# A change to a kernel

A Trainium2 kernel in raw Bass. Each change is traced through the code before it is run; then its result is given, and at the end why.

## The inputs

From the reference program:

~~~python
D_MODEL = 1024
BATCH = 1
SEQ = 2048
DEPTH = 1
DEC_BATCH = 8
DEC_SEQ = 4
PAST_LEN = 2048
PAGE_SIZE = 128
W_GROUP = D_MODEL // 4
D_MIX = 4 * W_GROUP
N_HEADS = 4
HEAD_DIM = W_GROUP // N_HEADS
N_IN_COLS = 9 * W_GROUP
CONV_A = 4
CONV_B = 3
RGLRU_C = 8.0
POOL_WINDOWS = (2, 4, 8, 16)
POOL_BUF = max(POOL_WINDOWS) - 1
POOL_GROUP = W_GROUP // len(POOL_WINDOWS)
D_FF = 4 * D_MODEL
Q_BLOCK = 128
SB_BIAS_INIT = -7.0
ALPHA = (2.0 * DEPTH) ** 0.25
BETA = (8.0 * DEPTH) ** -0.25
LN_EPS = 1e-5
kernel_name = "hybrid_parallel_heads_decode_step"
~~~

The reference program's inputs, by name, type and shape:

~~~text
x_prompt: float32 [1, 2048, 1024]
x_sample: float32 [8, 4, 1024]
cache_k: float32 [1, 160, 128, 4, 64]
cache_v: float32 [1, 160, 128, 4, 64]
state_rglru_h: float32 [1, 8, 256]
state_conv_a: float32 [1, 8, 3, 256]
state_conv_b: float32 [1, 8, 2, 256]
state_pool: float32 [1, 8, 15, 256]
page_table: int32 [8, 16]
ln_in_g: float32 [1024]
ln_in_b: float32 [1024]
w_in: float32 [1, 1024, 2304]
conv_a_w: float32 [1, 4, 256]
conv_a_b: float32 [1, 256]
lru_wa: float32 [1, 4, 64, 64]
lru_ba: float32 [1, 256]
lru_wx: float32 [1, 4, 64, 64]
lru_bx: float32 [1, 256]
lru_lambda: float32 [1, 256]
conv_b_w: float32 [1, 3, 256]
sb_bias: float32 [1, 4]
pool_w: float32 [1, 4, 64, 64]
pool_scale: float32 [1, 256]
w_out: float32 [1, 1024, 1024]
ln1_g: float32 [1, 1024]
ln1_b: float32 [1, 1024]
w_ff1: float32 [1, 1024, 4096]
w_ff2: float32 [1, 4096, 1024]
ln2_g: float32 [1, 1024]
ln2_b: float32 [1, 1024]
~~~

## The kernel

This version passes the check below. Parts that the changes do not touch are left out, as marked.

~~~python
from contextlib import ExitStack, contextmanager
import numpy as np
import concourse.bass as bass
from concourse import mybir
F32 = mybir.dt.float32
F32R = mybir.dt.float32r
I32 = mybir.dt.int32
ACT = mybir.ActivationFunctionType
ALU = mybir.AluOpType
P = 128
D = 1024
KT = D // P
SEQ = 2048
DECB, DECT = 8, 4
SMP = DECB * DECT
TOK = SEQ + SMP
BLK = 416
NB = TOK // BLK
ROW = 104
NR = BLK // ROW
NC_IN = 18
FT = 32
HF = FT // 2
NN = 8
# ... lines 25 to 35 left out
HD = 64
# ... lines 37 to 46 left out
EPS = 1e-5
# ... lines 48 to 50 left out
FAR = -1e30
XA, GA, XB, GB, GC, Q, K, V, XP = range(9)
ORDER = [(g, c) for g in (XA, GA, XB, GC, GB, XP, K, V, Q) for c in (0, 1)]
AT = {gc: n for n, gc in enumerate(ORDER)}
K0 = AT[K, 0]
# ... lines 56 to 63 stand in the diff
    return tile[:, a:a + DECB * (halo + DECT)].rearrange("p (b t) -> p b t", b=DECB)
def new_of(tile):
    return tile[:, SEQ:TOK].rearrange("p (b t) -> p b t", b=DECB)
def tile_of(t, k):
    return t[:, bass.ds(k, 1), :].rearrange("p o t -> p (o t)")
# ... lines 69 to 103 left out
SLOTS = N_UNITS + 4
SHARE = (50, 50, SLOTS - ALONE - 100)
SLOT_AT = {}
for _b, _n in enumerate(SHARE):
    for _j in range(_n):
# ... lines 109 to 114 stand in the diff
    return v, i, CHW if a < c else (i + 1) * P, a == c
def build(nc, x_all, w_all, pvec, lnp, rows2, gates_a, gates_x, poolw, sbh, sbr, masks, ident_d, ck, cv, ptab,
          st_h, st_a, st_b, st_p, y_out, kv_out, so_out):
    ctx = ExitStack()
    with ctx:
        def sb(name, shape, dt=F32, stack=ctx):
            return stack.enter_context(nc.sbuf_tensor(name, shape, dt))
        def sem(name):
            return ctx.enter_context(nc.semaphore(name))
        proj_d = nc.dram_tensor("proj_scratch", (NC_IN, P, TOK), F32, kind="Internal").ap()
        x1_d = nc.dram_tensor("x1_scratch", (KT, P, TOK), F32, kind="Internal").ap()
        y_d = nc.dram_tensor("mixed_scratch", (KT, P, TOK), F32, kind="Internal").ap()
# ... lines 127 to 129 left out
        PS = ctx.enter_context(nc.psum_tensor("PS", [P, 8, 512], F32))
        ident = sb("ident", [P, P])
        raw = sb("w_raw", [P, 2, KT * P])
        wh = sb("w_hi", [P, 2, KT * P], F32R)
        wl = sb("w_lo", [P, 2, KT * P], F32R)
        pv = sb("pv", [P, 2, NPV])
        ln_gb = sb("ln_gb", [P, 4, KT])
# ... lines 137 to 140 left out
        bn = sb("bn", [P, 4, 2, 6])
        mv = sb("mv", [P, 4, 2])
        var = sb("var", [P, 4])
        std = sb("std", [P, 4])
        rstd = sb("rstd", [P, 4])
        nmr = sb("nmr", [P, 4])
        gsel = sb("gsel", [P, 2, 3, P])
        lam = sb("lam", [P, 2, 8])
        so = sb("so", [P, 2, SO_N])
        ptb = sb("ptb", [1, DECB * NPG], I32)
        tri = sb("tri", [P, P])
# ... lines 152 to 165 stand in the diff
            MW = SEQ + BUFP + DECB * (BUFP + DECT)
            mx = [sb(f"mx{n}", [P, MW], F32, e2) for n in range(8)]
            qbd = sb("qbd", [P, 2368], F32, e2)
            kqs = sb("kqs", [P, 6, SMP], F32, e2)
            kpg = sb("kpg", [P, RING, 4, 2 * P], F32, e2)
# ... lines 171 to 175 left out
        with ExitStack() as e:
            whc = sb("w_hi_c", [P, KT * P], F32R, e)
            wlc = sb("w_lo_c", [P, KT * P], F32R, e)
            ah = sb("a_hi", [P, KT, BLK], F32R, e)
            al = sb("a_lo", [P, KT, BLK], F32R, e)
            hh = sb("h_hi", [P, KT, BLK], F32R, e)
            hl = sb("h_lo", [P, KT, BLK], F32R, e)
            acc = sb("mlp_sum", [P, KT, BLK], F32, e)
            xr = sb("x_residual", [P, KT, BLK], F32, e)
# ... lines 185 to 209 left out
                    ycs = sb("ycs", [P, 2, SMP], F32, e4)
        def w_hi(n):
            return wh[:, n % 3, :] if n % 3 < 2 else whc[:, :]
        def w_lo(n):
            return wl[:, n % 3, :] if n % 3 < 2 else wlc[:, :]
# ... lines 215 to 227 stand in the diff
        s_xc, s_gps, s_gev = sem("xc_made"), sem("gate_product_done"), sem("gate_evacuated")
        s_mxa, s_mxv = sem("mix_act_made"), sem("mix_dve_made")
        s_mst = [sem("ya_stored"), sem("yb_stored"), sem("yd_stored")]
        s_lam = sem("lambda_step")
        s_mfree = sem("mix_tiles_free")
# ... lines 233 to 257 left out
        s_xfa, s_xfd = sem("x_full_even_made"), sem("x_full_odd_made")
# ... lines 259 to 261 left out
        def wait_apart(eng, sem, value):
            eng.wait_ge(sem, value)
            eng.nop(nofuse=True)
        class Tally:
            def __init__(self, eng, sem):
                self.eng, self.sem, self.base, self.n = eng, sem, 0, 0
            def up(self, ins):
                ins.then_inc(self.sem, 1)
                self.n += 1
            def sync(self):
                wait_apart(self.eng, self.sem, self.base + self.n)
# ... lines 273 to 276 left out
            def loop(self, count, per):
                base, n = self.base, self.n
                with self.eng.Fori(0, count) as i:
                    self.base, self.n = base + n + i * per, 0
                    yield i
                    assert self.n == per, (self.n, per)
                self.base, self.n = base, n + count * per
        block = ctx.enter_context(nc.Block())
        @block.sync
        def _(sp):
            n_const = [0]
# ... lines 288 to 328 stand in the diff
                    sp.dma_start(kqs[:, 2 * n + c, :], src[t + c, :, SEQ:TOK]).then_inc(s_kqs, 16)
            sp.wait_ge(s_pt, 16)
            with sp.Fori(0, NPG // 4) as c:
                for b in range(DECB):
                    ids = [sp.value_load(ptb[0:1, bass.ds(c * 4 + (b * NPG + g), 1)], min_val=0, max_val=ck.shape[0] - 1)
                           for g in range(4)]
                    sp.wait_ge(s_ktr, c * DECB + (b + 1))
                    for g in range(4):
                        sp.dma_start(kpg[:, b % RING, g, :], ck[bass.ds(ids[g], 1)].rearrange("o p n -> p (o n)")).then_inc(
# ... lines 338 to 344 left out
            def load_weights(n):
                sp.wait_ge(s_wl, n + (NC_IN - 1))
                sp.dma_start(raw[:, n % 2, :], w_all[tile_at(n)]).then_inc(s_raw[n % 2], 16)
# ... lines 348 to 367 left out
            def load_v(v):
# ... lines 369 to 371 left out
                sp.dma_start(vst[:, :], kv_out[2 + h // 2, HD * (h % 2):HD * (h % 2) + HD, a * CHW:(a + 1) * CHW]).then_inc(s_vin2, 16)
# ... lines 373 to 384 left out
            def cols(b):
                return slice(b * BLK, (b + 1) * BLK)
            def load_x1(b):
                if b:
                    sp.wait_ge(s_fev, (b - 1) * FT + KT)
                sp.dma_start(xr[:, :, :], x1_d[:, :, cols(b)].rearrange("k p t -> p k t")).then_inc(s_x1in, 16)
            def load_y(b):
                if b:
                    sp.wait_ge(s_bt, NB * KT + b * KT)
                if b > 1:
                    sp.wait_ge(s_out, 16 * NR * (b - 1))
                for k in (0, 6):
                    w = 4 if k == 0 else 2
                    sp.dma_start(yin[:, k:k + w, :], y_d[k:k + w, :, cols(b)].rearrange("k p t -> p k t")).then_inc(s_yin, 16)
            def load_y_attention(b):
# ... lines 400 to 402 left out
                sp.dma_start(yin[:, 4:6, :], y_d[4:6, :, cols(b)].rearrange("k p t -> p k t")).then_inc(s_yin2, 16)
            def store_row(b, j):
                sp.wait_ge(s_row, b * NR + j + 1)
                sp.dma_start(y_out[b * BLK + j * ROW:b * BLK + (j + 1) * ROW], nat3[0:ROW, j, :]).then_inc(s_out, 16)
# ... lines 407 to 410 left out
            def sample_pages(m):
# ... lines 412 to 416 left out
                for g, page in enumerate(ids):
                    sp.dma_start(vpg[:, c, g, :], cv[bass.ds(page, 1)].rearrange("o p n -> p (o n)")).then_inc(s_vin[c], 16)
# ... lines 419 to 434 left out
            for n in range(N_STEPS):
# ... lines 436 to 451 left out
                if b == 3:
# ... lines 453 to 456 left out
                    if r == 44:
                        sp.wait_ge(s_yse, 4)
                        for c in range(2):
                            sp.dma_start(y_d[4 + c, :, SEQ:TOK], ycs[:, c, :]).then_inc(s_yst, 16)
            for j in range(NR):
                store_row(NB - 1, j)
# ... lines 463 to 500 stand in the diff
                pe.wait_ge(s_xc, 2 * c + (1 if what < 2 else 2))
                src = mx[2] if what < 2 else mx[5]
                for a in range(0, TOK, CHW):
                    w = min(CHW, TOK - a)
                    if mixed >= 2:
                        pe.wait_ge(s_gev, mixed - 1)
                    pe.matmul(PS[:, 6 + mixed % 2, 0:w], gsel[:, c, what, :], src[:, a:a + w], start=True, stop=True).then_inc(s_gps, 1)
# ... lines 508 to 510 left out
            def keys(c):
                for b in range(DECB + 1):
                    if b < DECB:
                        pe.wait_ge(s_kin[b % RING], c * (64 * DECB // RING) + 64 * (b // RING + 1))
                        pe.wait_ge(s_kte, c * DECB + (b + 1))
                        for h in range(2):
                            for g in range(4):
                                ins = pe.transpose(PS[:, 2 * (b % 2) + h, g * P:(g + 1) * P],
                                                   kpg[:, b % RING, g, h * P:(h + 1) * P], ident[:, :])
# ... lines 520 to 530 left out
            for c in range(2):
                pe.transpose(PS[0:SMP, 6 + c, 0:P], kqs[:, 4 + c, :], ident[:, :]).then_inc(s_vnt, 1)
            pe.wait_ge(s_qbd, 4)
            pe.sem_inc(s_ktr, RING)
            pe.sem_inc(s_kmm, 2)
            pe.sem_inc(s_sns, 1)
# ... lines 537 to 558 left out
            pe.transpose(PS[0:DECT, 5, 0:P], sS[:, PAST:PAST + DECT], ident[:, :]).then_inc(s_wtr, 1)
# ... lines 560 to 593 left out
            def weigh(v):
# ... lines 595 to 599 left out
                for j in range(4):
                    first = j * P if a == c else 0
# ... lines 602 to 644 left out
            def dense(n):
                kind, b, q, i = step_at(n)
                pe.wait_ge(s_wl, n + (NC_IN + 1))
# ... lines 648 to 652 left out
                for g, k in enumerate(order):
                    if i == 0:
                        if kind == "down":
                            pe.wait_ge(s_hl, b * FT + q * KT + k + 1)
                        elif kind == "up" and q == 0:
                            pe.wait_ge(s_xl, (NB + b) * KT + k + 1)
                        elif kind == "out" and g % 2 == 0:
                            pe.wait_ge(s_yl, b * 4 + g // 2 + 1)
                    w_h, w_l = w_hi(n)[:, k * P:(k + 1) * P], w_lo(n)[:, k * P:(k + 1) * P]
                    pe.matmul(out, w_h, mh_[:, k, :], start=(g == 0), stop=False)
                    pe.matmul(out, w_h, ml_[:, k, :], start=False, stop=False)
                    ins = pe.matmul(out, w_l, mh_[:, k, :], start=False, stop=(g == KT - 1))
# ... lines 665 to 667 left out
            def forward(src, e, j, lnb):
                for k in range(KT):
                    bank = 4 + 2 * (j % 2) + k // 4
                    ins = pe.transpose(PS[0:ROW, bank, (k % 4) * P:(k % 4 + 1) * P], src[:, k, j * ROW:(j + 1) * ROW], ident[:, :])
                ins.then_inc(s_ft, 1)
            def norm1_row(b, j):
                if j == 0:
                    pe.wait_ge(s_oev, (b + 1) * KT)
                if j >= 2:
                    pe.wait_ge(s_nat, NATB + b * NR + j - 1)
                forward(xr, 0, j, 0)
            def norm1_back(b, ks):
                for k in ks:
# ... lines 681 to 687 stand in the diff
                    ins.then_inc(s_bt, 1)
            def norm2_row(b, j):
                if j == 0:
                    pe.wait_ge(s_fev, (b + 1) * FT)
                if j >= 2:
                    pe.wait_ge(s_row, b * NR + j - 1)
# ... lines 694 to 696 left out
            for n in range(N_STEPS):
                b, r = divmod(n - KT, STEPS_B)
                if n == KT:
                    attention_paused(ALONE)
                    for j in range(NR):
                        norm1_row(0, j)
                    norm1_back(0, range(KT))
                if b >= 0:
# ... lines 705 to 715 left out
                    if b >= 1 and r == 8:
                        pe.wait_ge(s_row, b * NR)
                    if b == 3 and 8 <= r < 40:
                        sample_values(r - 8)
                if n in SLOT_AT:
                    attention(SLOT_AT[n])
                dense(n)
            for j in range(NR):
                norm2_row(NB - 1, j)
# ... lines 725 to 762 stand in the diff
                    w = min(CHW, TOK - a)
                    act.wait_ge(s_gps, n + 1)
                    act.activation(dst[:, a:a + w], PS[:, 6 + n % 2, 0:w], func, bias=bias, scale=scale).then_inc(s_gev, 1)
                    n += 1
                return n
            act.wait_ge(s_vnt, 2)
            for c in range(2):
                act.activation(vnat[:, c * P:(c + 1) * P], PS[0:SMP, 6 + c, 0:P], ACT.Copy).then_inc(s_vnat, 1)
            act.sem_inc(s_kte, 2)
            n = 0
            act.wait_ge(s_const, CONST_ALL)
            act.wait_ge(s_lam, 1)
            own.up(act.activation(lam[:, :, 1], lam[:, :, 0], ACT.Exp, scale=-1.0))
# ... lines 776 to 789 left out
            def pooled(c):
# ... lines 791 to 794 left out
                act.sem_inc(s_mxa, 1)
            def new_scores():
                act.wait_ge(s_zn, 1)
                act.activation(sS[:, PAST:PAST + DECT], PS[:, 5, 0:DECT], ACT.Sigmoid, bias=bias_h[:, NH:NH + 1], scale=HD ** -0.5)
                act.activation(nS[:, PAST:PAST + DECT], PS[:, 5, 0:DECT], ACT.Sigmoid, bias=nbias_h[:, NH:NH + 1],
                               scale=-HD ** -0.5).then_inc(s_sns, 1)
            def keys(c):
                for b in range(DECB):
                    act.wait_ge(s_ktr, c * DECB + (b + RING + 1))
                    act.wait_ge(s_kmm, c * DECB + (b + 1))
                    act.activation(kts[:, b % 2, :, :], PS[:, 2 * (b % 2):2 * (b % 2) + 2, :], ACT.Copy).then_inc(s_kte, 1)
# ... lines 806 to 808 left out
                act.activation(nS[:, own_c], PS[:, 4, :], ACT.Sigmoid, bias=nbias_h[:, NH:NH + 1], scale=-HD ** -0.5).then_inc(s_sns, 1)
# ... lines 810 to 817 left out
            for g in range(4):
                act.wait_ge(s_wtr, g + 1)
                act.activation(wtS[:, 4 * g:4 * g + 4, :].rearrange("p a b -> p (a b)"), PS[:, g, :], ACT.Copy).then_inc(s_wte, 1)
            act.wait_ge(s_wtr, 5)
            act.activation(wtN[:, :], PS[0:DECT, 5, 0:P], ACT.Copy).then_inc(s_wte, 1)
            pooled(1)
            def round_q(w):
# ... lines 825 to 827 left out
                act.activation(qs[:, w % 2, :], qst[:, :], ACT.Copy).then_inc(s_qhi, 1)
            def round_k(v):
# ... lines 830 to 832 left out
                act.activation(khl[:, v % 2, 0, :], kst[:, :], ACT.Copy).then_inc(s_khi, 1)
            def round_v(v):
# ... lines 835 to 837 left out
                act.activation(vhl[:, :, 0:HD], PS[:, 4, 0:4 * HD].rearrange("p (j d) -> p j d", d=HD), ACT.Copy).then_inc(s_vhi, 1)
            def sigmoids(t):
# ... lines 840 to 848 left out
                act.activation(nP[:, t % 6, 0:w], PS[:, 6, 0:w], ACT.Sigmoid, scale=-HD ** -0.5, bias=nbias_h[:, h:h + 1]).then_inc(s_sn, 1)
            def round_w(t):
# ... lines 851 to 855 left out
                act.activation(wth[:, 0:nj, i * P:(i + 1) * P], PS[:, 5 + 2 * (t % 2), 0:w].rearrange("p (j q) -> p j q", q=P),
                               ACT.Copy).then_inc(s_wth, 1)
            def low_part(w):
# ... lines 859 to 861 left out
                act.activation(ytm[:, :], PS[HD:P, 3, :], ACT.Copy).then_inc(s_ylow, 1)
# ... lines 863 to 875 left out
            def hi_ahead(n):
# ... lines 877 to 880 left out
                act.wait_ge(s_raw[n % 2], 16 * (NC_IN // 2 + 1 + n // 2))
                act.activation(w_hi(n), raw[:, n % 2, :], ACT.Copy).then_inc(s_wh, 1)
            def hidden(n):
# ... lines 884 to 888 left out
                act.activation(hf[:, f % 2, :], PS[:, n % 3, 0:BLK], ACT.Relu).then_inc(s_r, 1)
# ... lines 890 to 892 left out
                act.activation(hh[:, i, :], hf[:, f % 2, :], ACT.Copy).then_inc(s_hh, 1)
            def split_y(b, g):
# ... lines 895 to 901 left out
                act.activation(ah[:, k:k + 2, :], yin[:, k:k + 2, :], ACT.Copy).then_inc(s_yh, 1)
            def row_std(e):
                j = e % NR
                act.wait_ge(s_ve, NB + e + 1)
                act.activation(std[0:ROW, j:j + 1], var[0:ROW, j:j + 1], ACT.Sqrt).then_inc(s_std, 1)
            def row_norm(e, n1):
                j = e % NR
                act.wait_ge(s_nmr, NB + n1 + 1)
                bank = 4 + 2 * (j % 2)
                if j == 0:
                    act.wait_ge(s_yl, (n1 // NR + 1) * 4)
                norm(PS[0:ROW, bank:bank + 2, :].rearrange("p a b -> p (a b)"), nat3[0:ROW, j, :], j, j)
            def norm1_rows(b, js):
                e = NR * max(0, 2 * b - 1)
                for j in js:
                    row_std(e + j)
                for j in js:
                    row_norm(e + j, b * NR + j)
            def norm1_back(b, ks):
                for k in ks:
                    if k % 2 == 0:
# ... lines 923 to 931 stand in the diff
            round_q(0)
            round_k(0)
            for tau in range(ALONE):
                attention(tau)
            for g in range(4):
# ... lines 937 to 959 left out
                        norm1_back(b, (6, 7))
                    if b >= 1 and r in (1, 3, 5, 7):
                        norm2_std(b - 1, r // 2)
            for j in range(NR):
                norm2_std(NB - 1, j)
# ... lines 965 to 1020 stand in the diff
            def conv(dst, src, c, col, taps, halo, bias):
                ext = ext_of(src, halo)
                dst_s = dst[:, SEQ:TOK].rearrange("p (b t) -> p b t", b=DECB)
                for j in range(taps):
                    for d_, s_ in ((dst[:, 0:SEQ], src[:, j:j + SEQ]), (dst_s, ext[:, :, j:j + DECT])):
                        if j == 0:
                            own.up(dve.tensor_scalar(d_, s_, pv[:, c, col:col + 1], bias, ALU.mult, ALU.add))
                        else:
                            own.up(dve.scalar_tensor_tensor(out=d_, in0=s_, scalar=pv[:, c, col + j:col + j + 1], in1=d_,
                                                            op0=ALU.mult, op1=ALU.add))
                    own.sync()
            dve.wait_ge(s_const, CONST_ALL)
            op(dve.tensor_scalar(nbias_h[:, :], bias_h[:, :], -1.0, None, ALU.mult))
            L = lambda n: lam[:, :, n]
            lamv = pv[:, :, PLAM]
            op(dve.tensor_scalar(L(4), lamv, -1.0, None, ALU.mult))
            dve.tensor_tensor(L(0), lamv, L(4), ALU.max).then_inc(s_lam, 1)
            dve.wait_ge(s_act, 1)
            dve.tensor_scalar(L(2), L(1), 1.0, None, ALU.add).then_inc(s_lam, 1)
# ... lines 1040 to 1049 left out
            dve.tensor_scalar(L(7), L(5), RC / 2, None, ALU.mult).then_inc(s_lam, 1)
            op(dve.memset(qbd[:, :], 0.0))
            dve.wait_ge(s_kqs, 96)
            for h in range(NH):
                rows = slice(HD * (h % 2), HD * (h % 2) + HD)
                a = (h // 2) * P + h * DECT
                dst = qbd[rows, a:a + DECB * 272].rearrange("p (b s) -> p b s", s=272)[:, :, 0:DECT]
                dve.tensor_copy(dst, kqs[rows, h // 2, :].rearrange("p (b t) -> p b t", b=DECB)).then_inc(s_qbd, 1)
            def sample_weights():
# ... lines 1059 to 1066 left out
                dve.tensor_tensor(sS[:, :], sS[:, :], pS[:, 1:W + 1], ALU.mult).then_inc(s_ws, 1)
            for c in range(2):
# ... lines 1069 to 1071 left out
                dve.sem_inc(s_xc, 1)
# ... lines 1073 to 1093 left out
                dve.tensor_tensor(T(6), T(6), T(1), ALU.mult).then_inc(s_mxv, 1)
                dve.wait_ge(s_mxv, 2 * c + 1)
                dve.sem_inc(s_mfree, 1)
# ... lines 1097 to 1107 left out
                dve.tensor_tensor(T(4), T(4), T(2), ALU.mult).then_inc(s_mxv, 1)
                dve.wait_ge(s_mxv, 2 * c + 2)
                dve.sem_inc(s_mfree, 1)
# ... lines 1111 to 1143 left out
                dve.sem_inc(s_xc, 1)
                dve.sem_inc(s_mfree, 1)
            def round_q(w):
                dve.wait_ge(s_qhi, w + 1)
                dve.tensor_tensor(qs[HD:P, w % 2, :], qst[HD:P, :], qs[HD:P, w % 2, :].bitcast(F32), ALU.subtract).then_inc(s_qlo, 1)
            def round_k(v):
                dve.wait_ge(s_khi, v + 1)
                dve.tensor_tensor(khl[:, v % 2, 1, :], kst[:, :], khl[:, v % 2, 0, :].bitcast(F32), ALU.subtract).then_inc(s_klo, 1)
            def round_v(v):
                dve.wait_ge(s_vhi, v + 1)
                dve.tensor_tensor(vhl[:, :, HD:P], PS[:, 4, 0:4 * HD].rearrange("p (j d) -> p j d", d=HD), vhl[:, :, 0:HD].bitcast(F32),
                                  ALU.subtract).then_inc(s_vlo, 1)
# ... lines 1156 to 1162 left out
            def mult(t):
# ... lines 1164 to 1190 left out
            def lo_ahead(n):
                if n >= N_STEPS:
                    return
                dve.wait_ge(s_wh, n + (NC_IN + 1))
                dve.tensor_tensor(w_lo(n), raw[:, n % 2, :], w_hi(n).bitcast(F32), ALU.subtract).then_inc(s_wl, 1)
            def result(n):
# ... lines 1197 to 1199 left out
                if kind == "out":
                    if o == 0:
                        dve.wait_ge(s_x1in, 16 * (b + 1))
                    dve.scalar_tensor_tensor(out=xr[:, o, :], in0=xr[:, o, :], scalar=ALPHA, in1=ps, op0=ALU.mult,
                                             op1=ALU.add).then_inc(s_oev, 1)
                elif q == 0:
                    if o == 0 and b:
                        dve.wait_ge(s_ft, NR * (2 * b + 1))
                    dve.scalar_tensor_tensor(out=acc[:, o, :], in0=xr[:, o, :], scalar=ALPHA, in1=ps, op0=ALU.mult,
                                             op1=ALU.add).then_inc(s_fev, 1)
                else:
                    dve.tensor_tensor(acc[:, o, :], acc[:, o, :], ps, ALU.add).then_inc(s_fev, 1)
            def hidden_lo(n):
# ... lines 1213 to 1215 left out
                dve.tensor_tensor(hl[:, i, :], hf[:, f % 2, :], hh[:, i, :].bitcast(F32), ALU.subtract).then_inc(s_hl, 1)
            def split_y(b, g):
                k = KORD[2 * g]
                dve.wait_ge(s_yh, b * 4 + g + 1)
                dve.tensor_tensor(al[:, k:k + 2, :], yin[:, k:k + 2, :], ah[:, k:k + 2, :].bitcast(F32), ALU.subtract).then_inc(s_yl, 1)
            def row_var(e):
# ... lines 1222 to 1228 left out
                dve.tensor_scalar(var[0:ROW, j:j + 1], mv[0:ROW, j, 1:2], EPS, None, ALU.add).then_inc(s_ve, 1)
            def row_rstd(e):
                j = e % NR
                dve.wait_ge(s_std, NB + e + 1)
                op(dve.reciprocal(rstd[0:ROW, j:j + 1], std[0:ROW, j:j + 1]))
            def norm1_rows(b, js):
# ... lines 1235 to 1237 left out
                for j in js:
                    row_rstd(e + j)
                    dve.scalar_tensor_tensor(out=nmr[0:ROW, j:j + 1], in0=mv[0:ROW, j, 0:1], scalar=-1.0,
                                             in1=rstd[0:ROW, j:j + 1], op0=ALU.mult, op1=ALU.mult).then_inc(s_nmr, 1)
            def norm1_back(b, ks):
                for k in ks:
                    if k % 2:
                        dve.wait_ge(s_bt, (NB + b) * KT + k + 1)
                        dve.tensor_scalar(xr[:, k, :], PS[:, 4 + k % 4, 0:BLK], ln_gb[:, 2, k:k + 1], ln_gb[:, 3, k:k + 1],
                                          ALU.mult, ALU.add).then_inc(s_xfd, 1)
                for k in ks:
                    dve.wait_ge(s_xh, (NB + b) * KT + k + 1)
                    dve.tensor_tensor(al[:, k, :], xr[:, k, :], ah[:, k, :].bitcast(F32), ALU.subtract).then_inc(s_xl, 1)
            def norm2_row(b, j):
# ... lines 1252 to 1260 left out
                dve.scalar_tensor_tensor(out=row, in0=row, scalar=rstd[0:ROW, j:j + 1], in1=gb2[0:ROW, 1, :], op0=ALU.mult,
                                         op1=ALU.add).then_inc(s_row, 1)
            def sample_result():
                dve.wait_ge(s_vnuse, DECB)
                for h in range(NH):
                    rows = slice(HD * (h % 2), HD * (h % 2) + HD)
                    src = PS[rows, 3, 64 * (h // 2):64 * (h // 2) + DECB * 8].rearrange("p (b s) -> p b s", s=8)
                    src = src[:, :, DECT * (h % 2):DECT * (h % 2) + DECT]
                    dve.tensor_copy(ycs[rows, h // 2, :].rearrange("p (b t) -> p b t", b=DECB), src).then_inc(s_yse, 1)
# ... lines 1270 to 1309 left out
            for j in range(NR):
                norm2_row(NB - 1, j)
        @block.gpsimd
        def _(pool):
            own = Tally(pool, s_pool)
# ... lines 1315 to 1322 stand in the diff
                for dst, t in ((mx[0][:, BUFA:BUFA + SEQ], XA), (mx[1][:, 0:SEQ], GA)):
                    pool.dma_start(dst, proj_d[AT[t, c], :, 0:SEQ]).then_inc(s_mld[0], 16)
                pool.dma_start(ext_of(mx[0], BUFA)[:, :, BUFA:], new_of(proj_d[AT[XA, c]])).then_inc(s_mld[0], 16)
                pool.dma_start(ext_of(mx[0], BUFA)[:, :, 0:BUFA], st_a[c]).then_inc(s_mld[0], 16)
                pool.dma_start(mx[1][:, SEQ:TOK], proj_d[AT[GA, c], :, SEQ:TOK]).then_inc(s_mld[0], 16)
                pool.dma_start(hs[:, c, :], st_h[c]).then_inc(s_mld[0], 16)
                pool.wait_ge(s_mxv, 2 * c + 1)
                pool.dma_start(y_d[0 + c], mx[6][:, 0:TOK]).then_inc(s_mst[0], 16)
                pool.wait_ge(s_mfree, 3 * c + 1)
                pool.dma_start(mx[0][:, 0:TOK], proj_d[AT[XB, c]]).then_inc(s_mld[1], 16)
                pool.dma_start(mx[1][:, 0:TOK], proj_d[AT[GC, c]]).then_inc(s_mld[1], 16)
                pool.dma_start(mx[2][:, 0:TOK], proj_d[AT[GB, c]]).then_inc(s_mld[1], 16)
                pool.dma_start(ext_of(mx[3], BUFB)[:, :, 0:BUFB], st_b[c]).then_inc(s_mld[1], 16)
                pool.wait_ge(s_mxv, 2 * c + 2)
                pool.dma_start(y_d[2 + c], mx[4][:, 0:TOK]).then_inc(s_mst[1], 16)
                pool.wait_ge(s_mfree, 3 * c + 2)
                pool.dma_start(mx[0][:, BUFP:BUFP + SEQ], proj_d[AT[XP, c], :, 0:SEQ]).then_inc(s_mld[2], 16)
                pool.dma_start(ext_of(mx[0], BUFP)[:, :, BUFP:], new_of(proj_d[AT[XP, c]])).then_inc(s_mld[2], 16)
                pool.dma_start(ext_of(mx[0], BUFP)[:, :, 0:BUFP], st_p[c]).then_inc(s_mld[2], 16)
                pool.wait_ge(s_mxa, c + 1)
                pool.dma_start(y_d[6 + c], mx[6][:, 0:TOK]).then_inc(s_mst[2], 16)
# ... lines 1344 to 1361 left out
def kernel(**inputs):
# ... lines 1363 to 1370 left out
    w_all = np.concatenate([w_in, w_o, w_1[:NN]] + iteration)
# ... lines 1372 to 1418 left out
~~~

## The check

Each version is built for the chip and then run in the instruction-level simulator with its race detector on. The run must end, and the outputs must be finite and agree with the reference within bounds. A version can fail by a data race, a semaphore race, a deadlock, NaN or inf, wrong values, a read of memory that it has not written, or a refusal by the build. The simulator fills memory that was never written with NaN and refuses most reads of bytes that still belong to an earlier tile.

## Change 1, to the kernel above

~~~diff
--- before.py
+++ after.py
@@ -56,8 +56,8 @@
 PCW, PCB, PBA, PBX, PLAM, PBW, PSC, PINV, NPV = 0, 4, 5, 6, 7, 8, 11, 12, 13
 SO_H, SO_A, SO_B, SO_P = 0, 1 + DECB, 1 + DECB + BUFA * (1 + DECB), 1 + DECB + (BUFA + BUFB) * (1 + DECB)
 SO_N = (1 + DECB) * (1 + BUFA + BUFB + BUFP)
-NAT0 = NR
-NATB = NAT0 + NR * NB
+NATB = NR * NB
+XFB = NB * KT // 2
 CONST_ALL = 16 * 18
 def ext_of(tile, halo):
     a = SEQ + halo
@@ -109,6 +109,15 @@
         SLOT_AT[base_of(_b) + 8 + _j] = ALONE + sum(SHARE[:_b]) + _j
 KORD = (0, 1, 2, 3, 6, 7, 4, 5)
 NEED = (4, 8, 12, 16, 16)
+GRP = 4
+P_STEPS = [(p, b) for b in range(NB) for p in range(GRP)] + [(p, b) for p in range(GRP, NC_IN) for b in range(NB)]
+N_P = len(P_STEPS)
+STG = 4
+STORES = [16 * len(range(u, N_P, STG)) for u in range(STG)]
+def p_slot(p):
+    return (p + 2) % 4
+def last_p_step(p):
+    return max(j for j, (q, b) in enumerate(P_STEPS) if q == p)
 def unit(t):
     v, i = divmod(t, 4)
     c, h, a = SETS[v]
@@ -152,14 +161,28 @@
         above = sb("above_diagonal", [P, P], F32R)
         ident_r = sb("ident_r", [P, P], F32R)
         with ExitStack() as e1:
-            xh = sb("x_hi", [P, KT, TOK], F32R, e1)
-            xl = sb("x_lo", [P, KT, TOK], F32R, e1)
+            whp = sb("w_hi_p", [P, 2, KT * P], F32R, e1)
+            wlp = sb("w_lo_p", [P, 2, KT * P], F32R, e1)
+            xha = sb("x_hi", [P, NB - 1, KT, BLK], F32R, e1)
+            xla = sb("x_lo", [P, NB - 1, KT, BLK], F32R, e1)
+            rows_a = sb("rows_a", [P, NR, D], F32, e1)
+            xf = sb("x_full", [P, 4, BLK], F32, e1)
+            stage = sb("stage", [P, STG, BLK], F32, e1)
             with ExitStack() as e:
-                xin = sb("xin", [P, NR, D], F32, e)
-                nat1 = sb("nat1", [P, NR, D], F32, e)
-                t1 = sb("t1", [P, KT, BLK], F32, e)
+                xhb = sb("x_hi_last", [P, KT, BLK], F32R, e)
+                xlb = sb("x_lo_last", [P, KT, BLK], F32R, e)
             with ExitStack() as e:
-                stage = sb("stage", [P, 2, TOK], F32, e)
+                rows_b = sb("rows_b", [P, NR, D], F32, e)
+        def x_hi(b):
+            return xha[:, b, :, :] if b < NB - 1 else xhb[:, :, :]
+        def x_lo(b):
+            return xla[:, b, :, :] if b < NB - 1 else xlb[:, :, :]
+        def x_rows(b):
+            return rows_b if b % 2 else rows_a
+        def wp_hi(p):
+            return wh[:, p_slot(p), :] if p_slot(p) < 2 else whp[:, p_slot(p) - 2, :]
+        def wp_lo(p):
+            return wl[:, p_slot(p), :] if p_slot(p) < 2 else wlp[:, p_slot(p) - 2, :]
         with ExitStack() as e2:
             wtS = sb("wtS", [P, NPG, P], F32, e2)
             wtN = sb("wtN", [DECT, P], F32, e2)
@@ -215,13 +238,13 @@
         s_const = sem("const_in")
         s_raw = [sem("raw_in0"), sem("raw_in1")]
         s_wh, s_wl = sem("w_hi_made"), sem("w_lo_made")
-        s_xin, s_t1st = sem("xin_in"), sem("x1_stored")
+        s_xin, s_t1st = [sem("xin_in_a"), sem("xin_in_b")], [sem("x1_stored_a"), sem("x1_stored_b")]
         s_ve, s_std, s_nmr = sem("var_made"), sem("std_made"), sem("nmr_made")
         s_nat = sem("tile_normalised")
         s_bt = sem("back_transposed")
-        s_xh, s_xf, s_xl = sem("x_hi_made"), sem("x_full_made"), sem("x_lo_made")
-        s_grp, s_ev1 = sem("proj_group_done"), sem("proj_evacuated")
-        s_stg = [sem("stage_stored0"), sem("stage_stored1")]
+        s_xh, s_xl = sem("x_hi_made"), sem("x_lo_made")
+        s_pst, s_ev1 = sem("proj_step_done"), sem("proj_evacuated")
+        s_stg = [sem(f"stage_stored{n}") for n in range(STG)]
         s_act, s_dve, s_pool = sem("act_own"), sem("dve_own"), sem("pool_own")
         s_mld = [sem("mix_loaded_a"), sem("mix_loaded_b"), sem("mix_loaded_d")]
         s_mzero = sem("mix_halo_zeroed")
@@ -288,41 +311,69 @@
             def const(dst, src):
                 sp.dma_start(dst, src).then_inc(s_const, 16)
                 n_const[0] += 16
-            def load_raw(slot, tile):
-                sp.dma_start(raw[:, slot, :], w_all[bass.ds(tile, 1)].rearrange("o p n -> p (o n)")).then_inc(
-                    s_raw[slot], 16)
-            sp.sem_inc(s_nat, NAT0)
+            def load_raw(p):
+                if p >= 2:
+                    sp.wait_ge(s_wl, p - 1)
+                sp.dma_start(raw[:, p % 2, :], w_all[p]).then_inc(s_raw[p % 2], 16)
+            def load_rows(b):
+                if b >= 2:
+                    sp.wait_ge(s_bt, (b - 1) * KT)
+                for j in range(NR):
+                    at = b * BLK + j * ROW
+                    sp.dma_start(x_rows(b)[0:ROW, j, :], x_all[at:at + ROW]).then_inc(s_xin[b % 2], 16)
+            def store_x1(b, k):
+                sp.wait_ge(s_xfa, b * 4 + k // 2 + 1)
+                sp.wait_ge(s_xfd, b * 4 + k // 2 + 1)
+                sp.dma_start(x1_d[k:k + 2, :, b * BLK:(b + 1) * BLK].rearrange("k p t -> p k t"), xf[:, k % 4:k % 4 + 2, :]).then_inc(s_t1st[k // 2 % 2], 16)
+            def store_stage(j):
+                p, b = P_STEPS[j]
+                dst = kv_out[p - K0] if K0 <= p < K0 + 4 else proj_d[p]
+                sp.wait_ge(s_ev1, j + 1)
+                sp.dma_start(dst[:, b * BLK:(b + 1) * BLK], stage[:, j % STG, :]).then_inc(s_stg[j % STG], 16)
             const(ident[:, :], ident_d)
             const(ln_gb[:, :, :], lnp)
-            load_raw(0, 0)
-            load_raw(1, 1)
-            with sp.Fori(0, NB) as b:
-                sp.wait_ge(s_nat, b * NR + NAT0)
-                sp.dma_start(xin[0:ROW], x_all[bass.ds(b * BLK, BLK)].rearrange("(j p) d -> p j d", p=ROW)).then_inc(
-                    s_xin, 16)
+            load_rows(0)
+            load_raw(0)
+            load_raw(1)
+            load_rows(1)
+            load_raw(2)
+            load_raw(3)
             const(pv[:, :, :], pvec)
             const(mask[:, :], masks)
             const(bias_h[:, 0:NH], sbh)
             const(bias_h[:, NH:NH + 1], sbr)
+            for b in range(NB):
+                store_x1(b, 0)
+                if b:
+                    store_stage(b * GRP - 4)
+                    store_stage(b * GRP - 3)
+                store_x1(b, 2)
+                if b:
+                    store_stage(b * GRP - 2)
+                store_x1(b, 4)
+                store_x1(b, 6)
+                if b + 2 < NB:
+                    load_rows(b + 2)
+                if b == 0:
+                    load_raw(4)
+                    load_raw(5)
+                if b:
+                    store_stage(b * GRP - 1)
             sp.wait_ge(s_mzero, 1)
             for c in range(2):
                 for n, src in enumerate((gates_a, gates_x, poolw)):
                     for h in range(2):
                         const(gsel[HD * h:HD * h + HD, c, n, HD * h:HD * h + HD], src[2 * c + h])
             assert n_const[0] == CONST_ALL
-            def proj_steps(first, last, dst):
-                with sp.Fori(first // 2, last // 2) as i:
-                    for u in range(2):
-                        sp.wait_ge(s_wl, i * 2 + (u + 1))
-                        load_raw(u, i * 2 + (u + 2))
-                        sp.wait_ge(s_ev1, i * 10 + (5 * u + 10))
-                        sp.dma_start(dst[bass.ds(i * 2 + (u - (first if dst is kv_out else 0)), 1)].rearrange(
-                            "o p t -> p (o t)"), stage[:, u, :]).then_inc(s_stg[u], 16)
-            proj_steps(0, K0, proj_d)
-            proj_steps(K0, K0 + 4, kv_out)
-            proj_steps(K0 + 4, NC_IN, proj_d)
-            for u in range(2):
-                sp.wait_ge(s_stg[u], 16 * (NC_IN // 2) + 16)
+            for j in range((NB - 1) * GRP, N_P):
+                p, b = P_STEPS[j]
+                store_stage(j)
+                if p >= GRP and b == 1 and p + 2 < NC_IN + 2:
+                    load_raw(p + 2)
+            for u in range(STG):
+                sp.wait_ge(s_stg[u], STORES[u])
+            for m in s_t1st:
+                sp.wait_ge(m, 16 * NB * 2)
             sp.dma_start(ptb[:, :], ptab).then_inc(s_pt, 16)
             for c in range(2):
                 for n, (src, t) in enumerate(((proj_d, AT[Q, 0]), (kv_out, 0), (kv_out, 2))):
@@ -463,38 +514,42 @@
             sp.wait_ge(s_out, 16 * NR * NB)
         @block.tensor
         def _(pe):
-            def back(b, base, nat, ks=range(KT)):
-                for k in ks:
-                    if k >= 4:
-                        pe.wait_ge(s_xf, b * KT + (base + k - 3))
-                    for j in range(NR):
-                        ins = pe.transpose(PS[:, 4 + k % 4, j * ROW:(j + 1) * ROW], nat[0:ROW, j, k * P:(k + 1) * P],
-                                           ident[0:ROW, 0:ROW])
-                    ins.then_inc(s_bt, 1)
-            def step(slot, out, moving, first, last):
+            def turn_back(b, k):
+                if k == 0:
+                    pe.wait_ge(s_nat, NR * (b + 1))
+                if k >= 4 or b:
+                    pe.wait_ge(s_xfd if k % 2 else s_xfa, b * 4 + (k - 4) // 2 + 1)
+                for j in range(NR):
+                    ins = pe.transpose(PS[:, 4 + k % 4, j * ROW:(j + 1) * ROW], x_rows(b)[0:ROW, j, k * P:(k + 1) * P],
+                                       ident[0:ROW, 0:ROW])
+                ins.then_inc(s_bt, 1)
+            def project(j):
+                p, b = P_STEPS[j]
+                pe.wait_ge(s_wl, p + 1)
+                if j >= 3:
+                    pe.wait_ge(s_ev1, j - 2)
+                out = PS[:, j % 3, 0:BLK]
                 for k in range(KT):
-                    mh, ml = moving(k)
-                    w_h, w_l = wh[:, slot, k * P:(k + 1) * P], wl[:, slot, k * P:(k + 1) * P]
-                    pe.matmul(out, w_h, mh, start=(first and k == 0), stop=False)
-                    pe.matmul(out, w_h, ml, start=False, stop=False)
-                    ins = pe.matmul(out, w_l, mh, start=False, stop=(last and k == KT - 1))
-                return ins
+                    if p == 0:
+                        pe.wait_ge(s_xl, b * KT + k + 1)
+                    w_h, w_l = wp_hi(p)[:, k * P:(k + 1) * P], wp_lo(p)[:, k * P:(k + 1) * P]
+                    pe.matmul(out, w_h, x_hi(b)[:, k, :], start=(k == 0), stop=False)
+                    pe.matmul(out, w_h, x_lo(b)[:, k, :], start=False, stop=False)
+                    ins = pe.matmul(out, w_l, x_hi(b)[:, k, :], start=False, stop=(k == KT - 1))
+                ins.then_inc(s_pst, 1)
             pe.wait_ge(s_const, 32)
-            with pe.Fori(0, NB) as b:
-                pe.wait_ge(s_nat, b * NR + (NAT0 + NR))
-                back(b, 0, nat1)
-            pe.wait_ge(s_xh, NB * KT)
-            pe.wait_ge(s_xl, NB * KT)
-            with pe.Fori(0, NC_IN // 2) as i:
-                for u in range(2):
-                    pe.wait_ge(s_wh, i * 2 + (u + 1))
-                    pe.wait_ge(s_wl, i * 2 + (u + 1))
-                    for b in range(NB):
-                        pe.wait_ge(s_ev1, i * 10 + (5 * u + b + 1))
-                        cols = slice(b * BLK, (b + 1) * BLK)
-                        step(u, PS[:, b, 0:BLK], lambda k: (xh[:, k, cols], xl[:, k, cols]), True, True).then_inc(s_grp, 1)
+            for k in range(KT):
+                turn_back(0, k)
+            for b in range(NB):
+                for p in range(GRP):
+                    if b + 1 < NB and p >= 2:
+                        for k in range(4 * p - 8, 4 * p - 4):
+                            turn_back(b + 1, k)
+                    project(b * GRP + p)
+            for j in range(NB * GRP, N_P):
+                project(j)
             pe.wait_ge(s_const, CONST_ALL)
-            pe.wait_ge(s_ev1, NB * NC_IN + NB)
+            pe.wait_ge(s_ev1, N_P)
             mixed = 0
             def mixer_product(c, what):
                 nonlocal mixed
@@ -681,7 +736,7 @@
                     if k == 0:
                         pe.wait_ge(s_nat, NATB + b * NR + NR)
                     if k >= 4:
-                        pe.wait_ge(s_xfd if k % 2 else s_xfa, b * 4 + (k - 4) // 2 + 1)
+                        pe.wait_ge(s_xfd if k % 2 else s_xfa, XFB + b * 4 + (k - 4) // 2 + 1)
                     for j in range(NR):
                         ins = pe.transpose(PS[:, 4 + k % 4, j * ROW:(j + 1) * ROW], nat3[0:ROW, j, k * P:(k + 1) * P],
                                            ident[0:ROW, 0:ROW])
@@ -725,38 +780,68 @@
         @block.scalar
         def _(act):
             own = Tally(act, s_act)
-            def split_hi(slot, uses):
-                act.wait_ge(s_raw[slot], uses * 16)
-                act.activation(wh[:, slot, :], raw[:, slot, :], ACT.Copy).then_inc(s_wh, 1)
+            def split_hi(p):
+                act.wait_ge(s_raw[p % 2], 16 * (p // 2 + 1))
+                if p >= 4:
+                    act.wait_ge(s_pst, last_p_step(p - 4) + 1)
+                act.activation(wp_hi(p), raw[:, p % 2, :], ACT.Copy).then_inc(s_wh, 1)
             def norm(src, dst, j, col):
                 act.activation(dst, src, ACT.Identity, bias=nmr[0:ROW, col:col + 1], scale=rstd[0:ROW, col:col + 1]).then_inc(s_nat, 1)
-            def back_hi(b, base, full, hi, ks=range(KT)):
-                for k in ks:
-                    wait_apart(act, s_xf, b * KT + (base + k + 1))
-                    act.activation(hi(k), full[:, k, :], ACT.Copy).then_inc(s_xh, 1)
-            act.wait_ge(s_const, 32)
-            split_hi(0, 1)
-            split_hi(1, 1)
-            with act.Fori(0, NB) as b:
+            def block_std(b):
                 act.wait_ge(s_ve, b + 1)
                 act.activation(std[0:ROW, :], var[0:ROW, :], ACT.Sqrt).then_inc(s_std, 1)
+            def block_norm(b):
                 act.wait_ge(s_nmr, b + 1)
                 for j in range(NR):
-                    norm(xin[0:ROW, j, :], nat1[0:ROW, j, :], j, j)
-                back_hi(b, 0, t1, lambda k: xh[:, k, bass.ds(b * BLK, BLK)])
-                act.wait_ge(s_xf, b * KT + KT)
-                act.dma_start(x1_d[:, :, bass.ds(b * BLK, BLK)].rearrange("k p t -> p k t"), t1[:, :, :]).then_inc(s_t1st, 16)
-            act.sem_inc(s_ev1, 5)
-            act.sem_inc(s_stg[0], 16)
-            act.sem_inc(s_stg[1], 16)
-            act.wait_ge(s_t1st, 16 * NB + 16)
-            with act.Fori(0, NC_IN // 2) as i:
-                for u in range(2):
-                    act.wait_ge(s_stg[u], i * 16 + 16)
-                    for b in range(NB):
-                        act.wait_ge(s_grp, i * 10 + (5 * u + b + 1))
-                        act.activation(stage[:, u, b * BLK:(b + 1) * BLK], PS[:, b, 0:BLK], ACT.Copy).then_inc(s_ev1, 1)
-                    split_hi(u, i + 2)
+                    norm(x_rows(b)[0:ROW, j, :], x_rows(b)[0:ROW, j, :], j, j)
+            def block_back(b, ks):
+                for k in ks:
+                    if k % 2 == 0:
+                        q = b * 4 + k // 2
+                        act.wait_ge(s_bt, b * KT + k + 1)
+                        if q >= 2:
+                            act.wait_ge(s_t1st[q % 2], 16 * (q // 2))
+                            act.wait_ge(s_xl, b * KT + k - 3)
+                        act.activation(xf[:, k % 4, :], PS[:, 4 + k % 4, 0:BLK], ACT.Identity, bias=ln_gb[:, 1, k:k + 1],
+                                       scale=ln_gb[:, 0, k:k + 1]).then_inc(s_xfa, 1)
+                        wait_apart(act, s_xfa, b * 4 + k // 2 + 1)
+                    else:
+                        act.wait_ge(s_xfd, b * 4 + k // 2 + 1)
+                    act.activation(x_hi(b)[:, k, :], xf[:, k % 4, :], ACT.Copy).then_inc(s_xh, 1)
+            def put_out(j):
+                act.wait_ge(s_pst, j + 1)
+                if j >= STG:
+                    act.wait_ge(s_stg[j % STG], 16 * (j // STG))
+                act.activation(stage[:, j % STG, :], PS[:, j % 3, 0:BLK], ACT.Copy).then_inc(s_ev1, 1)
+            act.wait_ge(s_const, 32)
+            block_std(0)
+            block_norm(0)
+            split_hi(0)
+            split_hi(1)
+            block_std(1)
+            for b in range(NB):
+                j = (b - 1) * GRP
+                if b:
+                    put_out(j)
+                    put_out(j + 1)
+                block_back(b, range(4))
+                if b:
+                    put_out(j + 2)
+                block_back(b, range(4, KT))
+                if b == 0:
+                    split_hi(2)
+                    split_hi(3)
+                if b + 1 < NB:
+                    block_norm(b + 1)
+                if b + 2 < NB:
+                    block_std(b + 2)
+                if b:
+                    put_out(j + 3)
+            for j in range((NB - 1) * GRP, N_P):
+                p, b = P_STEPS[j]
+                put_out(j)
+                if b == NB - 1 and p + 4 < NC_IN + 2:
+                    split_hi(p + 4)
             def gates(n0, c, dst, func, bias, scale=1.0):
                 n = n0
                 for a in range(0, TOK, CHW):
@@ -923,9 +1008,9 @@
                         act.wait_ge(s_bt, (NB + b) * KT + k + 1)
                         act.activation(xr[:, k, :], PS[:, 4 + k % 4, 0:BLK], ACT.Identity, bias=ln_gb[:, 3, k:k + 1],
                                        scale=ln_gb[:, 2, k:k + 1]).then_inc(s_xfa, 1)
-                        wait_apart(act, s_xfa, b * 4 + k // 2 + 1)
+                        wait_apart(act, s_xfa, XFB + b * 4 + k // 2 + 1)
                     else:
-                        act.wait_ge(s_xfd, b * 4 + k // 2 + 1)
+                        act.wait_ge(s_xfd, XFB + b * 4 + k // 2 + 1)
                     act.activation(ah[:, k, :], xr[:, k, :], ACT.Copy).then_inc(s_xh, 1)
             def norm2_std(b, j):
                 row_std(NR * min(2 * b + 2, 2 * NB - 1) + j)
@@ -965,56 +1050,73 @@
         @block.vector
         def _(dve):
             own = Tally(dve, s_dve)
-            def split_lo(slot, n_hi):
-                dve.wait_ge(s_wh, n_hi)
-                dve.tensor_tensor(wl[:, slot, :], raw[:, slot, :], wh[:, slot, :].bitcast(F32), ALU.subtract).then_inc(s_wl, 1)
-            def moments(srcs, width, seq):
-                for j, src in enumerate(srcs):
+            def split_lo(p):
+                dve.wait_ge(s_wh, p + 1)
+                dve.tensor_tensor(wp_lo(p), raw[:, p % 2, :], wp_hi(p).bitcast(F32), ALU.subtract).then_inc(s_wl, 1)
+            def block_var(b):
+                dve.wait_ge(s_xin[b % 2], 16 * NR * (b // 2 + 1))
+                for j in range(NR):
                     for h in range(2):
-                        ins = dve.bn_stats(bn[0:ROW, j, h, :], src[:, h * 512:(h + 1) * 512])
+                        ins = dve.bn_stats(bn[0:ROW, j, h, :], x_rows(b)[0:ROW, j, h * 512:(h + 1) * 512])
                 own.up(ins)
                 own.sync()
-                for j in range(width):
+                if b:
+                    dve.wait_ge(s_nmr, b)
+                for j in range(NR):
                     ins = dve.bn_aggr(mv[0:ROW, j, :], bn[0:ROW, j, :, :])
                 own.up(ins)
                 own.sync()
-                dve.tensor_scalar(var[0:ROW, 0:width], mv[0:ROW, 0:width, 1], EPS, None, ALU.add).then_inc(s_ve, 1)
-                dve.wait_ge(s_std, seq + 1)
-                own.up(dve.reciprocal(rstd[0:ROW, 0:width], std[0:ROW, 0:width]))
+                if b:
+                    dve.wait_ge(s_std, b)
+                dve.tensor_scalar(var[0:ROW, :], mv[0:ROW, :, 1], EPS, None, ALU.add).then_inc(s_ve, 1)
+            def block_nmr(b):
+                dve.wait_ge(s_std, b + 1)
+                if b:
+                    dve.wait_ge(s_nat, NR * b)
+                own.up(dve.reciprocal(rstd[0:ROW, :], std[0:ROW, :]))
                 own.sync()
-                dve.scalar_tensor_tensor(out=nmr[0:ROW, 0:width], in0=mv[0:ROW, 0:width, 0], scalar=-1.0,
-                                         in1=rstd[0:ROW, 0:width], op0=ALU.mult, op1=ALU.mult).then_inc(s_nmr, 1)
-            def back_lo(b, base, full, hi, lo, which, ks=range(KT)):
-                ks = list(ks)
-                for n in range(len(ks) + 1):
-                    if n < len(ks):
-                        k = ks[n]
-                        dve.wait_ge(s_bt, b * KT + (base + k + 1))
-                        dve.tensor_scalar(full(k), PS[:, 4 + k % 4, 0:BLK], ln_gb[:, which, k:k + 1], ln_gb[:, which + 1, k:k + 1],
-                                          ALU.mult, ALU.add).then_inc(s_xf, 1)
-                    if n:
-                        k = ks[n - 1]
-                        dve.wait_ge(s_xf, b * KT + (base + k + 1))
-                        dve.wait_ge(s_xh, b * KT + (base + k + 1))
-                        dve.tensor_tensor(lo(k), full(k), hi(k).bitcast(F32), ALU.subtract).then_inc(s_xl, 1)
+                dve.scalar_tensor_tensor(out=nmr[0:ROW, :], in0=mv[0:ROW, :, 0], scalar=-1.0, in1=rstd[0:ROW, :], op0=ALU.mult,
+                                         op1=ALU.mult).then_inc(s_nmr, 1)
+            def block_back(b, ks):
+                for k in ks:
+                    if k % 2:
+                        q = b * 4 + k // 2
+                        dve.wait_ge(s_bt, b * KT + k + 1)
+                        if q >= 2:
+                            dve.wait_ge(s_t1st[q % 2], 16 * (q // 2))
+                            dve.wait_ge(s_xh, b * KT + k - 3)
+                        dve.tensor_scalar(xf[:, k % 4, :], PS[:, 4 + k % 4, 0:BLK], ln_gb[:, 0, k:k + 1], ln_gb[:, 1, k:k + 1],
+                                          ALU.mult, ALU.add).then_inc(s_xfd, 1)
+                        for d in (k - 1, k):
+                            dve.wait_ge(s_xh, b * KT + d + 1)
+                            dve.tensor_tensor(x_lo(b)[:, d, :], xf[:, d % 4, :], x_hi(b)[:, d, :].bitcast(F32), ALU.subtract).then_inc(s_xl, 1)
             dve.memset(gsel[:, :, :, :], 0.0).then_inc(s_mzero, 1)
             dve.wait_ge(s_tri, 1)
             dve.tensor_copy(above[:, :], tri[:, :])
-            dve.sem_inc(s_t1st, 16)
             dve.wait_ge(s_const, 32)
             dve.tensor_copy(ident_r[:, :], ident[:, :]).then_inc(s_sel, 1)
-            split_lo(0, 1)
-            split_lo(1, 2)
-            with own.loop(NB, 3) as b:
-                dve.wait_ge(s_xin, b * 16 + 16)
-                moments([xin[0:ROW, j, :] for j in range(NR)], NR, b)
-                dve.wait_ge(s_t1st, b * 16 + 16)
-                cols = bass.ds(b * BLK, BLK)
-                back_lo(b, 0, lambda k: t1[:, k, :], lambda k: xh[:, k, cols], lambda k: xl[:, k, cols], 0)
-            with dve.Fori(0, NC_IN // 2) as i:
-                for u in range(2):
-                    dve.wait_ge(s_grp, i * 10 + (5 * u + 5))
-                    split_lo(u, i * 2 + (u + 3))
+            block_var(0)
+            block_nmr(0)
+            split_lo(0)
+            split_lo(1)
+            block_var(1)
+            for b in range(NB):
+                block_back(b, range(4))
+                if b + 1 < NB:
+                    block_nmr(b + 1)
+                block_back(b, range(4, KT))
+                if b == 0:
+                    split_lo(2)
+                    split_lo(3)
+                if b + 2 < NB:
+                    block_var(b + 2)
+            for p in range(GRP, NC_IN + 2):
+                split_lo(p)
+            dve.wait_ge(s_pst, N_P)
+            for u in range(STG):
+                dve.wait_ge(s_stg[u], STORES[u])
+            for m in s_t1st:
+                dve.wait_ge(m, 16 * NB * 2)
             def op(ins):
                 own.up(ins)
                 own.sync()
@@ -1315,8 +1417,8 @@
             own.op(pool.memset(tri[:, :], 0.0))
             pool.affine_select(out=tri[:, :], in_=tri[:, :], compare_op=ALU.is_gt, fill=FAR, base=0, pattern=[[-1, P]],
                                channel_multiplier=1).then_inc(s_tri, 1)
-            for u in range(2):
-                pool.wait_ge(s_stg[u], 16 * (NC_IN // 2) + 16)
+            for u in range(STG):
+                pool.wait_ge(s_stg[u], STORES[u])
             for c in range(2):
                 if c:
                     pool.wait_ge(s_mfree, 3 * c)
~~~

### Trace

1. The hunks, in order.
   - Constants: `NATB` 24→20, `NAT0` gone, new `XFB` = 5·8//2 = 20.
   - Scheduling tables: `GRP`, `P_STEPS`, `N_P`, `STG`, `STORES`, `p_slot`, `last_p_step`.
   - SBUF under `e1`: `whp`, `wlp`, `xha`, `xla`, `rows_a`, `xf`, `stage`, with `xhb`/`xlb` overlaying `rows_b`.
   - Semaphores: `s_xin`, `s_t1st` become pairs, `s_stg` four, `s_pst` replaces `s_grp`, `s_xf` goes.
   - Sync queue: `load_raw`, `load_rows`, `store_x1`, `store_stage` and their order.
   - TensorE: `turn_back` on banks 4–7, `project` on banks 0–2.
   - Second-layer waits on `s_xfa`/`s_xfd` shift by `XFB`.
   - ScalarE: `split_hi`, `block_*`, `put_out`. VectorE: `split_lo`, `block_*`. GpSimd: waits `STORES`.

2. Tables. NB = 5, so `P_STEPS` has 20 steps (p 0–3 inside each b), then 14·5 = 70, giving `N_P` = 90. Step j = 16, 17, 18, 19 is (0,4), (1,4), (2,4), (3,4); j = 20 is (4,0), j = 21 is (4,1), j = 24 is (4,4). `STORES` is 16·23, 16·23, 16·22, 16·22. `last_p_step(p)` is 16+p for p<4.

3. Space, in bytes per partition. Before: 2·66560 + (16384+16384+13312) = 179200. After: 8192·2 + 53248·2 + 16384 + 6656 + 6656 = 152576, plus max(26624, 16384) = 179200. The peak of this group is unchanged.

4. Does the `rows_b` overlay collide with `xhb`? `rows_b` serves b = 1, 3. `x_hi(4)` is first written after `act.wait_ge(s_bt, b * KT + k + 1)` = 33, so all 32 transposes of blocks 0–3 have finished; the Trainium skill's TensorE page states that matmuls (a transpose is one) start and complete in program order. `x_lo(4)` follows `s_xh`. Closed.

5. Are the row loads safe? `load_rows(2)` waits `s_bt` ≥ 8, that is all of block 0's reads of `rows_a`. `s_xin[0]` then counts 64 to 128, matching `16 * NR * (b // 2 + 1)` at b = 2. Blocks alternate semaphores, so no wait is filled by the other block. Closed.

6. Moments. `block_var(b)` guards `mv` with `s_nmr` ≥ b and `var` with `s_std` ≥ b; `block_nmr(b)` guards `rstd`/`nmr` with `s_nat` ≥ 4b. `block_std(1)` overwrites `std` only after `block_norm(0)` saw `s_nmr` ≥ 1, after the reciprocal. Closed.

7. `xf` slots. For k = 4, b = 0: q = 2, waits `s_t1st[0]` ≥ 16 (store q = 0) and `s_xl` ≥ 1 (VectorE's read of k = 0). For k = 0, b = 1: q = 4, waits 32 and `s_xl` ≥ 5, the read of k = 4 in block 0. The odd side waits `s_xh` the same way. VectorE's own read of an odd slot, against its later write: for b<4, k≥4 the `own.sync()` in `block_nmr` lies between. For b = 4 only the FIFO orders them, it seems. The skill's PSUM page calls the VectorE queue strict FIFO, and its VectorE page starts the next unheld op only about when the pipe empties; that makes it likely that the read is ahead, but neither is a wait or a drain. Not a likely fault.

8. PSUM 4–7. `turn_back(1,0)` waits `s_xfa` ≥ 4+(−2)+1 = 3, block 0's k = 4 evacuation; k = 1 waits `s_xfd` ≥ 3. Correct. Banks 0–2: `project(3)` waits `s_ev1` ≥ 1. Correct.

9. Does the first part progress? Sync issues `load_rows(0)`, raw 0, 1, `load_rows(1)`, then raw 2, 3 at `s_wl` ≥ 1, 2. VectorE reaches `split_lo(0)` and `split_lo(1)` with only `s_const` ≥ 32, rows 0 and ScalarE's `split_hi`. ScalarE's b = 0 trip ends with `split_hi(2)`, `split_hi(3)`, `block_norm(1)`, `block_std(2)`. The last needs `s_ve` ≥ 3, from rows 2, which Sync loads after `store_x1(0,6)` and `s_bt` ≥ 8. Sync then issues raw 4 and 5 at `s_wl` ≥ 3, 4. Middle trip b = 2, j = 4: `put_out(4)` needs `s_pst` ≥ 5 and `s_stg[0]` ≥ 16, from `store_stage(0)` in Sync's b = 1 trip. It progresses; `project(6)` waits `s_ev1` ≥ 4, met by `put_out(3)`. The b = 4 trip ends with `put_out(15)`, so `s_ev1` = 16.

10. Weight slots at the hand-over. `p_slot(18)` = 0 and `p_slot(19)` = 1, matching `w_hi(0)` and `w_hi(1)` in `wh`. Their earlier users are p = 14 and 15, waited for by `last_p_step(p - 4) + 1`. Closed.

11. Does raw weight 6 arrive before ScalarE needs it? ScalarE's tail starts at j = 16: `put_out(j)`, then `if b == NB - 1 and p + 4 < NC_IN + 2: split_hi(p + 4)`.
   - j = 16: `split_hi(4)` waits `s_raw[0]` ≥ 48 (loads 0, 2, 4) and `s_pst` ≥ 17: met.
   - j = 17: `split_hi(5)` waits `s_raw[1]` ≥ 48 (1, 3, 5) and `s_pst` ≥ 18: met.
   - j = 18: p = 2, b = 4, so `split_hi(6)` waits `act.wait_ge(s_raw[p % 2], 16 * (p // 2 + 1))` = `s_raw[0]` ≥ 64, which needs a fourth load into slot 0, `load_raw(6)`.

12. Where is `load_raw(6)` issued? Explicit calls cover 0 to 5. The remaining call is `if p >= GRP and b == 1 and p + 2 < NC_IN + 2: load_raw(p + 2)`; p + 2 = 6 needs p = 4, b = 1, which is j = 21. It follows `store_stage(21)`, which waits `sp.wait_ge(s_ev1, j + 1)` = 22.

13. Could `s_ev1` reach 22? Only `put_out` increments it, on ScalarE. At `split_hi(6)` ScalarE has run `put_out(0)` to `put_out(18)`, so it is 19. `put_out(19)` comes after `split_hi(6)` in ScalarE's program. Sync can store stage 18 and then stops at `store_stage(19)`, waiting for 20. ScalarE waits on `s_raw[0]` = 48 for 64.

14. Does another party break the cycle? Later `s_raw` loads (`load_weights`) lie later on the Sync queue. VectorE stops in `split_lo(6)` at `s_wh` ≥ 7, with six made. TensorE runs `project(19)`, `project(20)` (`s_ev1` ≥ 18) and `project(21)` (`s_ev1` ≥ 19), then stops at `project(22)`, which needs 20. GpSimd waits for `STORES`. Nothing adds to `s_raw[0]`, so the cycle holds on every schedule.

15. Remaining places. Second-layer counts start from 20 for `s_nat`, `s_xfa` and `s_xfd`, agreeing with `NATB` and `XFB`. GpSimd's first fills no longer follow a wait for all the x1 stores, but the printed sizes put `mx` at bytes 8704–79612 of the overlay and `xf` at 139264–145920. The omitted part of `e2` cannot be placed.

16. Weighing. Space, slots, banks and the statistics chain close. The reuse of `xf` is a weak possibility. The circle between ScalarE's `split_hi(6)` after step 18 and the Sync queue's `load_raw(6)` after step 21 is certain, and is met as the first group ends. The forecast is a deadlock.

Verdict before the run: it deadlocks (chance of passing: 3 in 100).

### Result

The version deadlocked.

~~~text
DeadlockException: Deadlock detected!
simulate(): machine quiescent with 52 timeline(s) still parked — deadlock:
  core 0 I-19866: parked on SemWait { wait: SyncWait { sync_type: semaphore, id: 101, ant_name: Some("raw_in0"), wait_mode: sem_ge_imm, wait_value: Some(64), wait_reg: None }, receive_overhead_ns: 4 }
  core 0 I-203: parked on SemWait { wait: SyncWait { sync_type: semaphore, id: 117, ant_name: Some("proj_evacuated"), wait_mode: sem_ge_imm, wait_value: Some(20), wait_reg: None }, receive_overhead_ns: 0 }
  core 0 I-25120: parked on SemWait { wait: SyncWait { sync_type: semaphore, id: 103, ant_name: Some("w_hi_made"), wait_mode: sem_ge_imm, wait_value: Some(7), wait_reg: None }, receive_overhead_ns: 7 }
[cut]
~~~

## Trying a fix

Steps 11 to 14 found it: `raw_in0` at 64 is `split_hi(6)`, `proj_evacuated` at 20 is TensorE or Sync, `w_hi_made` at 7 is `split_lo(6)`; the rest is cut. Every later load is late too: `load_raw(8)` follows step 31, but `split_hi(8)` follows step 24.

~~~diff
--- before.py
+++ after.py
@@ -369,6 +369,6 @@
                 p, b = P_STEPS[j]
                 store_stage(j)
-                if p >= GRP and b == 1 and p + 2 < NC_IN + 2:
-                    load_raw(p + 2)
+                if b == NB - 1 and p + 6 < NC_IN + 2:
+                    load_raw(p + 6)
             for u in range(STG):
                 sp.wait_ge(s_stg[u], STORES[u])
~~~

Loads 6 to 19 are still issued once each, now after the last store of tile p. `load_raw(p + 6)` waits for `split_lo(p + 4)`, whose `split_hi(p + 4)` directly follows the `put_out` just stored, so no circle remains. Raw 6 and 7 follow steps 16 and 17, ahead of their use at 18 and 19. What remains is a fault hidden behind the deadlock, perhaps the reuse of `xf` or an overlay in left-out lines. Chance of passing: 83 in 100.

The patched version passed the check.

The run confirms that no wait is left unsatisfied and that the outputs agree; the patched version was not run on a chip. The patch cures the fault: Sync issues loads 6 to 19 earlier and keeps their `s_wl` waits. It takes back no part of the change. The pass also shows no fault behind the deadlock. The one hunk mends every later load, so the printed code shows no other place.

## Why change 1 failed

The deciding rule comes from the code: each queue runs its waits in program order, so a load issued behind a store wait inherits whatever that store needs. Before the change, `proj_steps` issued `load_raw` ahead of the same tile's `s_ev1` wait, so a load never waited for that tile's evacuation. A chip would hang too; the Trainium skill's hang guide lists unsatisfiable semaphore waits as a cause (not run).

The trace in hindsight. The forecast was right, by the true cause. Steps 11 to 13 decided it.

Step 4: "all 32 transposes of blocks 0–3" is false. `s_bt` rises once per group of four, so there are 32 groups and 128 transposes.

Step 7: "For b = 4 only the FIFO orders them" is false for k = 1 and 3. `project(12)` waits `s_xl` up to 32 before `turn_back(4, k)`. It is false for k = 5 and 7 too: before the write VectorE waits for the `s_xh` of ScalarE's copy of k − 2, which waited for the `s_xfd` of VectorE's own write at k − 2, issued after that read. The step also misstates the VectorE page: there the next op waits for the pipe to empty, but one that is not held starts earlier.

Step 9: "with only `s_const` ≥ 32, rows 0 and ScalarE's `split_hi`" omits `dve.wait_ge(s_tri, 1)` and `s_std`.

Step 15 left the omitted part of `e2` open; the check found no fault there. The patched version keeps step 7's `xf` reuse unchanged, and the race detector accepted it.

To carry over. When a prefetch shares a queue with other waits, compare the step at which its queue issues each load with the step at which the consumer needs it, and check that no wait ahead of the load, a store's or any other, depends on work behind that consumer's wait.
